# A change to a kernel

A Trainium2 kernel in raw Bass. Each change is traced through the code before it is run; then its result is given, and at the end why.

## The inputs

From the reference program:

~~~python
D_MODEL = 1024
BATCH = 1
SEQ = 256
DEPTH = 2
N_MEM = 256
N_A_LAYERS = DEPTH // 2
N_B_LAYERS = DEPTH - N_A_LAYERS
QBLOCK = 128
TOK_HEADS = 12
HEAD_DIM = 64
MEM_HEADS = 4
MEM_HEAD_DIM = 64
TOK_WIDTH = TOK_HEADS * HEAD_DIM
MEM_WIDTH = MEM_HEADS * MEM_HEAD_DIM
MIX_WIDTH = TOK_WIDTH + MEM_WIDTH
MLA_Q_RANK = 256
MLA_KV_RANK = 128
MLA_NOPE = 64
MLA_ROPE = 32
MLA_V = HEAD_DIM
ROPE_THETA = 10000.0
MLA_IN = MLA_Q_RANK + MLA_KV_RANK + MLA_ROPE + MEM_WIDTH
NSA_GROUPS = 2
NSA_HPG = TOK_HEADS // NSA_GROUPS
NSA_BRANCHES = 3
CMP_LEN = 32
CMP_STRIDE = 16
CMP_HIDDEN = 256
SEL_LEN = 64
SEL_TOPK = 16
WINDOW = 512
NSA_IN = TOK_WIDTH + TOK_HEADS * NSA_BRANCHES + MEM_WIDTH
NSA_KV = NSA_BRANCHES * 2 * NSA_GROUPS * HEAD_DIM
D_FF = 2816
DN_ALPHA = (2 * DEPTH) ** 0.25
DN_BETA = (8 * DEPTH) ** -0.25
LN_EPS = 1e-5
RMS_EPS = 1e-6
NEG = -1e30
FORCE_BONUS = 1e4
N_MIXERS = 2
N_A_LAYERS_2 = (DEPTH + N_MIXERS - 1) // N_MIXERS
N_B_LAYERS_2 = DEPTH // N_MIXERS
def setup_inputs(seed=0):
    out = dict(first_inputs(seed))
    for name, value in second_inputs(seed + 1).items():
        if name != "x":
            out[name + "_2"] = value
    return out
def setup_inputs(seed=0):
    import zlib
    import numpy as np
    out = dict(_drawn_inputs(seed))
    spreads = {}
    factors = {'mla_q_norm_g': 8.0,
     'mla_kv_norm_g': 8.0,
     'cmp_pos': 3.388,
     'cmp_b1': 8.0,
     'norm_g_2': 3.07,
     'hg_norm_g_2': 8.0,
     'lru_b_a_2': 50.492,
     'lru_b_x_2': 36.223,
     'final_g_2': 8.694,
     'lru_conv_b_2': 3.328}
    for name, (base, spread) in spreads.items():
        noise = np.random.default_rng([zlib.crc32(name.encode()), seed]).standard_normal(out[name].shape)
        drawn = base * np.exp(spread * noise) if base else spread * noise
        out[name] = __import__('jax').numpy.asarray(drawn.astype(out[name].dtype))
    for name, factor in factors.items():
        out[name] = (out[name] * factor).astype(out[name].dtype)
    return out
~~~

## The kernel

This version passes the check below. Parts that the changes do not touch are left out, as marked.

~~~python
import math
from contextlib import ExitStack
import numpy as np
import concourse.bass as bass
from concourse import mybir
F32 = mybir.dt.float32
U32 = mybir.dt.uint32
BF16 = mybir.dt.bfloat16
R32 = mybir.dt.float32r
ALU = mybir.AluOpType
ACT = mybir.ActivationFunctionType
AXIS = mybir.AxisListType
P = 128
T = 256
DM = 1024
KC = DM // P
# ... lines 17 to 19 left out
FT = D_FF // P
# ... lines 21 to 24 left out
CMP_LEN, CMP_STRIDE, CMP_HIDDEN = 32, 16, 256
N_CMP = (T - CMP_LEN) // CMP_STRIDE + 1
# ... lines 27 to 30 left out
PEER_HEADS, NKEYS, TOPK = 8, 128, 16
# ... lines 32 to 39 left out
EXPERT_PIECES = NKEYS + 1
STREAM = (
    [("ffn0", 33), ("mla_in", 3), ("mla_up", 3), ("mem0", 3), ("out0", 4), ("ffn1", 33),
     ("nsa_kv", 5), ("cmp", 5), ("ffn2", 33), ("nsa_in", 5), ("mem1", 3), ("out1", 4), ("ffn3", 33),
     ("hg_in", 20), ("hg_out", 4), ("peer_q0", 9), ("experts0", EXPERT_PIECES),
     ("lru_in", 8), ("lru_gates", 4), ("lru_out", 4), ("peer_q1", 9), ("experts1", EXPERT_PIECES)])
N_PIECES = sum(n for _, n in STREAM)
def piece_base(name):
    at = 0
    for part, n in STREAM:
        if part == name:
            return at
        at += n
    raise KeyError(name)
def columns(parts):
    at, where = 0, {}
    for name, n in parts:
# ... lines 57 to 69 left out
FFN_PIECES = 33
# ... lines 71 to 93 left out
def build(nc, stream, ada_in, c_in, xT_in, params_in, consts_in, attn_in, masks_in, out):
    ctx = ExitStack()
    with ctx:
        def sb(name, shape, dt=F32):
            return ctx.enter_context(nc.sbuf_tensor(name, shape, dt))
        semaphores = {}
        def S(name):
            if name not in semaphores:
                semaphores[name] = ctx.enter_context(nc.semaphore(name))
            return semaphores[name]
# ... lines 104 to 108 left out
        xT = sb("xT", [P, KC, T])
# ... lines 110 to 132 left out
                return view.rearrange("p (a b c) -> p a b c", b=shape[1], c=shape[2])
            assert len(shape) == 1
            return view
        class Place:
            def __init__(self, at, end, memory=arena):
                self.at, self.end, self.memory = at, end, memory
            def take(self, *shape):
                at = self.at
                self.at += math.prod(shape)
                assert self.at <= self.end, (self.at, self.end)
                return carve(at, *shape, memory=self.memory)
        LATE = NKEYS * T - 2 * KC * T
        z = carve(LATE, KC, T)
        squares = carve(LATE + KC * T, KC, T)
        std = squares[:, 0, :]
        rstd = squares[:, 1, :]
        n_parts = 8 * HALF + 2 * KC * T + 8 * T
        rounded = nc.alloc_sbuf_tensor_at("rounded", [P, n_parts], F32, offset=arena_at + 4 * GATE_TILES * T)
        parts = Place(0, n_parts, rounded)
        w_high = parts.take(4, HALF)
        early = carve(GATE_TILES * T + parts.at, EARLY, T)
        parts.at += EARLY * T
        src_high = parts.take(KC, T)
        src_low = parts.take(KC, T)
        hid_high = parts.take(4, T)
        hid_low = parts.take(4, T)
        rows_at = Place(GATE_TILES * T + n_parts, NKEYS * T)
        second_rows = rows_at.take(2, GROUP, NKEYS // 2).bitcast(BF16)
        gate_parts = rows_at.take(3, T)
        def rows_in(buffer, at, n):
            half = GROUP * GATE_TILES // 2
            flat = buffer.rearrange("p a t -> p (a t)")[:, at * half:(at + n) * half].bitcast(BF16)
            return flat.rearrange("p (n b c) -> p n b c", b=GROUP, c=GATE_TILES)
        gate_bf16 = second_rows.rearrange("p n b c -> p (n b c)")[:, 0:3 * T].rearrange("p (a t) -> p a t", t=T)
        first_equal = rows_in(gated, 0, 2)
        first_rows = [rows_in(hidden, 0, 2), rows_in(hidden, 2, 2), rows_in(gated, 2, 2)]
        a = Place(0, LATE)
        attn = a.take(N_ATTN)
        masks = a.take(N_MASKS)
        masks_end = a.at
        ksel = a.take(GROUPS, T)
        kwin = a.take(GROUPS, T)
        vsw = a.take(TT, 2 * GROUPS * HD)
        kcmp = a.take(GROUPS, N_CMP)
        vcmp = a.take(GROUPS, HD)
        phase = a.at
        c_lat = a.take(3, T)
        c_sq = a.take(3, T)
# ... lines 181 to 209 left out
        Y = [ctx.enter_context(nc.psum_tensor(f"gather{i}", [P, 512], F32)) for i in range(4)]
        B = [ctx.enter_context(nc.psum_tensor(f"turn{i}", [P, 512], F32)) for i in range(4)]
        piece_loaded = [S(f"piece_loaded{i}") for i in range(SLOTS)]
        piece_done = S("piece_done")
        def mm(out, lhsT, rhs, start, stop):
            return nc.tensor.matmul(out, lhsT, rhs, start=start, stop=stop, skip_group_check=True)
        def arrive(pe, q, turns=0):
# ... lines 217 to 222 left out
        def split_mm(out, q, i, b, k, high, low, start, stop):
            wh = w_high[:, 2 * (i % 2) + b, k * P:(k + 1) * P].bitcast(R32)
            wl = ring_low[:, q % SLOTS, b * HALF + k * P:b * HALF + (k + 1) * P].bitcast(R32)
            xh, xl = high.bitcast(R32), low.bitcast(R32)
            mm(out, wh, xh, start, False)
            mm(out, wh, xl, False, False)
            return mm(out, wl, xh, False, stop)
        def part_base(stage):
            if stage < 4:
                return 2 * FFN_PIECES * stage
            return 8 * FFN_PIECES + (2 * EXPERT_PIECES - EARLY) * (stage - 4) - EARLY
        def project_pair(q, bank, src, ready=None):
            w = slot(q, 2, KC, P)
            for f in range(2):
                for k in range(KC):
                    if f == 0 and ready is not None:
                        ready(k)
                    last = mm(bank[:, f * T:(f + 1) * T], w[:, f, k, :], src[:, k, :], k == 0, k == KC - 1)
            return last
        block = ctx.enter_context(nc.Block())
        @block.sync
# ... lines 244 to 249 stand in the diff
            for q in range(2, SLOTS):
                load(q, q)
            rounds = N_PIECES // SLOTS
            with sp.Fori(1, rounds) as i:
                for s in range(SLOTS):
                    sp.wait_ge(piece_done, i * SLOTS + (s + 1 - SLOTS))
                    load(i * SLOTS + s, s)
            for q in range(rounds * SLOTS, N_PIECES):
                sp.wait_ge(piece_done, q - SLOTS + 1)
                load(q, q % SLOTS)
            for k in range(KC):
                sp.wait_ge(S("output_ready"), k + 1)
                sp.dma_start(out[:, k, :], hT[:, k, :]).then_inc(S("output_stored"), 16)
            sp.wait_ge(S("output_stored"), 16 * KC)
        def ffn_piece(m, kind, n):
            q0 = piece_base(f"ffn{m}")
            if kind == "up":
                return q0 + n if n < 2 else q0 + 2 + 6 * ((n - 2) // 4) + (0, 1, 3, 4)[(n - 2) % 4]
            return q0 + 4 + 6 * (n // 4) + 3 * (n % 4 // 2) if n < 20 else q0 + 32
        def heads_filled(n):
            q0 = piece_base("mla_up")
# ... lines 271 to 299 left out
        def units(m):
# ... lines 301 to 308 left out
            for n, u in enumerate(found):
# ... lines 310 to 312 left out
                u["first"] = before is None or (before["pair"], before["head"], before["tt"]) != group
# ... lines 314 to 373 left out
        def _(pe):
# ... lines 375 to 382 left out
                    if k % 2 == 0:
                        pe.wait_ge(S("squares_ready"), 4 * i + k // 2 + 1)
                    last = mm(B[1][:, 0:T], mean_mat, squares[:, k, :], k == 0, k == KC - 1)
                last.then_inc(S("var_ready"), 1)
            def normed(i):
                return lambda k: pe.wait_ge(S("input_ready"), KC * i + k + 1)
            def ffn(m):
                q0 = piece_base(f"ffn{m}")
                t0 = FT * m
                w0 = part_base(m)
                def half(i, b, turns):
                    pe.wait_ge(S("low_ready"), w0 + 2 * i + b + 1 + 12 * turns)
                def up(i, n, turns=0, first=False):
                    for f in range(2):
                        half(i, f, turns)
                        for k in range(KC):
                            if first and f == 0 and k % 2 == 0:
                                pe.wait_ge(S("source_ready"), 4 * m + k // 2 + 1)
                            last = split_mm(B[n % 4][:, f * T:(f + 1) * T], q0 + i, i, f, k,
# ... lines 402 to 408 stand in the diff
                        for d in range(KC):
# ... lines 410 to 416 stand in the diff
                def body(b, turns, first):
                    up(2, 2, turns)
                    up(3, 3, turns)
                    down(4, 0, t0 + 4 * b, turns, first=first)
                    up(5, 0, turns)
                    up(6, 1, turns)
                    down(7, 2, t0 + 4 * b + 2, turns)
# ... lines 424 to 430 stand in the diff
                    arrive(pe, q0 + i)
                    for f in range(2):
                        for k in range(KC):
                            if i == 0 and f == 0:
                                pe.wait_ge(S("mix_ready"), PAIRS * m + k + 1)
                            last = mm(Y[i][:, f * T:(f + 1) * T], slot(q0 + i, 2, KC, P)[:, f, k, :],
                                      oT[:, k, :], k == 0, k == KC - 1)
                    last.then_inc(piece_done, 1)
            def mem_kv(m, bank_free):
                q0 = piece_base(f"mem{m}")
                memT = slot(q0 + 2, KC, T)
                arrive(pe, q0)
                arrive(pe, q0 + 2)
                bank_free(0)
                project_pair(q0, B[0], memT).then_inc(piece_done, 1)
                arrive(pe, q0 + 1)
                bank_free(1)
                w = slot(q0 + 1, KC, T)
                for s in range(TT):
# ... lines 450 to 453 left out
            def attend(m):
                us, u0 = UNITS[m], UNIT_BASE[m]
                for n in range(len(us) + 3):
# ... lines 457 to 474 left out
                    if n >= 3:
# ... lines 476 to 478 left out
                        if u["pair"] >= 4 and u["first"]:
                            pe.wait_ge(S("mix_ready"), PAIRS * m + u["pair"] - 3)
                        acc = Y[u["pair"] % 4]
                        for s, v in enumerate(u["v"]):
                            last = mm(acc[u["half"]:u["half"] + HD, u["tt"] * P:(u["tt"] + 1) * P], v,
                                      probsT[:, j % 3, s * P:(s + 1) * P],
                                      u["first"] and s == 0, u["last"] and s == len(u["v"]) - 1)
# ... lines 486 to 492 left out
            def mla_projections():
                q0 = piece_base("mla_in")
                for i in range(3):
                    arrive(pe, q0 + i)
                    project_pair(q0 + i, B[i], xT, normed(0) if i == 0 else None).then_inc(piece_done, 1)
# ... lines 498 to 501 left out
                q0 = piece_base("mla_up")
# ... lines 503 to 536 left out
            def shared_keys():
                q0 = piece_base("nsa_kv")
                for i in range(4):
                    arrive(pe, q0 + i)
                    project_pair(q0 + i, B[i], xT, normed(2) if i == 0 else None).then_inc(piece_done, 1)
                arrive(pe, q0 + 4)
                w = slot(q0 + 4, KC, T)
                for s in range(TT):
                    for k in range(KC):
                        last = mm(Y[0][:, s * T:(s + 1) * T], xT[:, k, s * P:(s + 1) * P], w[:, k, :],
                                  k == 0, k == KC - 1)
                last.then_inc(piece_done, 1)
                q0 = piece_base("cmp")
# ... lines 550 to 562 left out
                for k in range(2):
                    mm(Y[1][:, 0:GROUPS * N_CMP], w[:, k, :], cmp_hid[:, 0, k, :], k == 0, k == 1)
                for g in range(GROUPS):
                    for k in range(2):
                        last = mm(Y[2][0:N_CMP, g * HD:(g + 1) * HD],
# ... lines 568 to 570 left out
            def nsa_projections():
                q0 = piece_base("nsa_in")
                for i in range(4):
                    arrive(pe, q0 + i)
                    project_pair(q0 + i, B[i], xT, normed(3) if i == 0 else None).then_inc(piece_done, 1)
                arrive(pe, q0 + 4)
                w = slot(q0 + 4, KC, HEADS * 3)
                for s in range(TT):
                    for k in range(KC):
                        last = mm(Y[0][:, s * 64:s * 64 + HEADS * 3], xT[:, k, s * P:(s + 1) * P],
                                  w[:, k, :], k == 0, k == KC - 1)
                last.then_inc(piece_done, 1)
            def hgrn():
                q0 = piece_base("hg_in")
# ... lines 585 to 589 left out
                for li in range(8):
                    i = li % 4
                    arrive(pe, q0 + 12 + li)
                    if li < 4:
                        w = slot(q0 + 12 + i, KC, T)
                        for s in range(TT):
                            for k in range(KC):
                                last = mm(Y[i][:, s * T:(s + 1) * T], hT[:, k, s * P:(s + 1) * P], w[:, k, :],
                                          k == 0, k == KC - 1)
                    else:
                        pe.wait_ge(S("hg_values"), i + 1)
                        last = project_pair(q0 + 12 + li, Y[i], hT)
# ... lines 602 to 614 left out
                for b4 in range(4):
                    pe.wait_ge(S("hg_gates"), b4 + 1)
                    for j in range(4):
                        hc = 4 * b4 + j
                        other = hc + 1 - 2 * (hc % 2)
                        last = mm(Y[b4][:, j * P:(j + 1) * P], hg_ek[0][:, hc, :], hg_eq[0][:, other, :],
# ... lines 621 to 633 left out
                for b4 in range(4):
                    pe.wait_ge(S("hg_o_squares"), b4 + 1)
                    last = mm(Y[b4][:, :], mean_mat, hg_far[:, 4 * b4:4 * b4 + 4, :].rearrange("p a t -> p (a t)"),
                              True, True)
                    last.then_inc(S("hg_o_sums"), 1)
                q0 = piece_base("hg_out")
                for i in range(4):
                    arrive(pe, q0 + i)
                    for f in range(2):
                        for k in range(KC):
                            if i == 0 and f == 0:
                                pe.wait_ge(S("hg_out_ready"), k + 1)
                            last = mm(Y[i][:, f * T:(f + 1) * T], slot(q0 + i, 2, KC, P)[:, f, k, :],
                                      hT[:, k, :], k == 0, k == KC - 1)
                    last.then_inc(piece_done, 1)
            def lru():
                q0 = piece_base("lru_in")
# ... lines 651 to 655 left out
                q0 = piece_base("lru_gates")
# ... lines 657 to 671 left out
                q0 = piece_base("lru_out")
                for i in range(4):
                    arrive(pe, q0 + i)
                    project_pair(q0 + i, Y[i], lru_out,
                                 (lambda k: pe.wait_ge(S("lru_mixed"), k // 2 + 1)) if i == 0 else None)\
                        .then_inc(piece_done, 1)
            def peer(l):
                q0 = piece_base(f"peer_q{l}")
                def scores(h):
# ... lines 681 to 683 left out
                    for j in range(4):
                        tt, hp = j // 2, 2 * h + j % 2
                        last = mm(Y[h % 4][:, j * P:(j + 1) * P], peer_qT[:, hp, tt * P:(tt + 1) * P],
# ... lines 687 to 701 left out
                q0 = piece_base(f"experts{l}")
# ... lines 703 to 716 left out
                q0 = piece_base(f"experts{l}")
# ... lines 718 to 726 left out
                    with pe.Fori(0, N_GROUPS // 4) as i:
                        for j in range(4):
                            pe.wait_ge(S("first_rows_ready"), i * 4 + (g0 + j + 1))
                            pe.wait_ge(S("low_rows_ready"), i * 4 + (g0 + j + 1))
                            pe.wait_ge(S("gate_rows_stored"), i * 4 + (f0 + j - 2))
                            for k in range(GROUP):
                                for part in range(3):
                                    last = mm(B[j][:, k * GATE_TILES:(k + 1) * GATE_TILES],
                                              second_rows[:, j % 2, k, :], first_rows[part][:, j % 2, k, :],
                                              part == 0, part == 2)
                            last.then_inc(S("gate_rows_filled"), 1)
                    pe.wait_ge(S("gate_rows_stored"), f0 + N_GROUPS)
                def up(n, turns=0):
                    pe.wait_ge(S("low_ready"), w0 + 2 * n + 1 + 24 * turns)
                    for k in range(KC):
                        last = split_mm(B[n % 3][:, 0:T], q0 + n, n, 0, k, src_high[:, k, :], src_low[:, k, :],
                                        k == 0, k == KC - 1)
                    last.then_inc(S("expert_scores"), 1)
                def down_tile(i, b, n, first=False, final=False):
# ... lines 746 to 751 stand in the diff
                    pe.wait_ge(S("expert_hidden"), e0 + n + 12 * turns)
                    down_tile(n, 1, n - 1, final=final).then_inc(piece_done, 2 if n == EARLY + 1 else 1)
                gates(0)
                for n in range(EARLY):
                    i, b = (EARLY + n) // 2, n % 2
                    pe.wait_ge(S("low_ready"), w0 + EARLY + n + 1)
                    pe.wait_ge(S("expert_hidden"), e0 + n + 1)
                    down_tile(i, b, n, first=n == 0)\
                        .then_inc(*((S("half_used"), 1) if b == 0 else (piece_done, 1)))
                for n in range(EARLY, EARLY + 12):
                    up(n)
                    if n > EARLY:
                        down(n)
                with pe.Fori(0, 3) as i:
                    for j in range(12):
                        up(EARLY + 12 + j, i)
                        down(EARLY + 12 + j, i)
                gates(1)
                with pe.Fori(0, 5) as i:
                    for j in range(12):
                        up(GATE_TILES + j, i)
                        down(GATE_TILES + j, i)
                for n in range(NKEYS - 4, NKEYS):
                    up(n)
                    down(n)
                down(NKEYS, final=True)
# ... lines 778 to 809 left out
        def _(act):
            def run(out, in_, func, **kw):
                return nc.scalar.activation(out, in_, func, **kw)
            def norm_roots(i):
                for b in range(4):
# ... lines 815 to 818 left out
                    else:
                        act.wait_ge(*((S("input_ready"), KC * 5 + 2 * b + 2) if i == 6 else
                                      (S("x_ready"), KC * (i - 7) + 2 * b + 2)))
                        run(squares[:, sl, :], xT[:, sl, :], ACT.Square).then_inc(S("squares_ready"), 1)
# ... lines 823 to 825 left out
            def source_high(stage, src, ready):
                for b in range(4):
                    if ready is not None:
                        act.wait_ge(S("input_ready"), KC * ready + 2 * b + 2)
                    sl = slice(2 * b, 2 * b + 2)
                    run(src_high[:, sl, :].bitcast(R32), src[:, sl, :], ACT.Copy).then_inc(S("source_high"), 1)
            def weight_high(q, i, b, turns=0):
                if b == 0:
                    arrive(act, q, turns)
                run(w_high[:, 2 * (i % 2) + b, :].bitcast(R32), ring[:, q % SLOTS, b * HALF:(b + 1) * HALF],
                    ACT.Copy).then_inc(S("high_ready"), 1)
            def ffn(m):
                q0 = piece_base(f"ffn{m}")
                def ada_sum(i, turns):
                    tile = ADA_PER_STAGE * m + i + 6 * turns
                    act.wait_ge(S("ada_products"), tile + 1)
                    prod = ada_prod[:, i % 2, :]
                    run(prod, prod, ACT.Copy, accum_out=mod[:, bass.ds(tile, 1)]).then_inc(S("ada_summed"), 1)
                def step(i, n, turns=0):
                    if m < ADA_STAGES:
                        ada_sum(i, turns)
                    if i + 2 < FFN_PIECES:
                        act.wait_ge(S("half_used"), FFN_PIECES * m + i + 1 + 6 * turns)
                        weight_high(q0 + i + 2, i, 0, turns)
                    act.wait_ge(piece_done, q0 + i + 1 + 6 * turns)
                    if n is not None:
# ... lines 852 to 861 stand in the diff
                    run(c_row, c_row, ACT.Silu).then_inc(S("c_ready"), 1)
                for i in range(2):
                    step(i, i)
                with act.Fori(0, 4) as b:
                    for i, n in zip(range(2, 8), (2, 3, None, 4, 5, None)):
                        step(i, n, b)
                for i, n in zip(range(26, 32), (2, 3, None, 4, 5, None)):
                    step(i, n)
            def mem_evac(m):
                q0 = piece_base(f"mem{m}")
                act.wait_ge(piece_done, q0 + 1)
                run(k_mem[:, :, :], B[0][:, :], ACT.Copy).then_inc(S("mem_ready"), 1)
                act.wait_ge(piece_done, q0 + 3)
                run(v_mem[:, :, :], B[1][:, :], ACT.Copy).then_inc(S("mem_ready"), 1)
            def attend(m):
                us, u0 = UNITS[m], UNIT_BASE[m]
                last = len(us)
                pair = 0
                for n in range(last + 5):
# ... lines 881 to 893 left out
                    if n >= 4 and us[n - 4 if n - 4 < last else last - 1]["closes"] and n - 4 < last:
                        act.wait_ge(S("head_done"), u0 + n - 3)
                        run(oT[:, pair, :], Y[pair % 4][:, 0:T], ACT.Copy).then_inc(S("mix_ready"), 1)
                        pair += 1
                assert pair == PAIRS
            def mla():
                q0 = piece_base("mla_in")
# ... lines 901 to 922 left out
            def shared():
                q0 = piece_base("nsa_kv")
# ... lines 925 to 928 left out
                run(vsw[:, :, :], Y[0][:, :], ACT.Copy).then_inc(S("shared_s"), 1)
                q0 = piece_base("cmp")
# ... lines 931 to 935 left out
                run(kcmp[:, :, :], Y[1][:, 0:GROUPS * N_CMP], ACT.Copy).then_inc(S("shared_s"), 1)
                act.wait_ge(S("vcmp_cleared"), 1)
                run(vcmp[0:N_CMP, :, :], Y[2][0:N_CMP, 0:GROUPS * HD], ACT.Copy).then_inc(S("shared_s"), 1)
            def nsa():
                q0 = piece_base("nsa_in")
# ... lines 941 to 945 left out
                for s in range(TT):
                    run(gate_t[:, s, :], Y[0][:, s * 64:s * 64 + HEADS * 3], ACT.Sigmoid)\
                        .then_inc(S("gates_raw"), 1)
            def hgrn():
                q0 = piece_base("hg_in")
                def take(i):
                    act.wait_ge(piece_done, q0 + i + 1)
                    dst, func = ((hg_bf, ACT.Sigmoid), (hg_bb, ACT.Sigmoid), (hg_q, ACT.Copy))[i // 4]
                    b4 = i % 4
                    run(dst[:, 4 * b4:4 * b4 + 4, :], B[b4][:, :], func).then_inc(S("hg_taken"), 1)
# ... lines 956 to 971 left out
                for li in range(8):
                    i = li % 4
                    act.wait_ge(piece_done, q0 + 13 + li)
                    if li < 4:
                        run(hg_v[:, :, i * T:(i + 1) * T], Y[i][:, :].rearrange("p (s v) -> p s v", s=2), ACT.Copy)\
                            .then_inc(S("hg_values"), 1)
                    else:
                        run(hg_g[:, 2 * i:2 * i + 2, :], Y[i][:, :], ACT.Silu).then_inc(S("hg_gates"), 1)
# ... lines 980 to 987 left out
                for b4 in range(4):
                    act.wait_ge(S("hg_level"), 33 + b4)
                    run(hg_far[:, 4 * b4:4 * b4 + 4, :], Y[b4][:, :], ACT.Copy).then_inc(S("hg_far"), 1)
# ... lines 991 to 996 left out
                for b4 in range(4):
                    act.wait_ge(S("hg_o_sums"), b4 + 1)
                    run(hg_std[:, 4 * b4:4 * b4 + 4, :], Y[b4][:, :], ACT.Sqrt, bias=eps[:, 1:2],
                        scale=float(DM / P)).then_inc(S("hg_o_std"), 1)
            def lru():
# ... lines 1002 to 1005 left out
                q0 = piece_base("lru_in")
# ... lines 1007 to 1015 left out
                q0 = piece_base("lru_gates")
# ... lines 1017 to 1051 left out
            def peer(l):
                source_high(4 + l, hT, 7 + 2 * l)
                q0 = piece_base(f"peer_q{l}")
# ... lines 1055 to 1060 left out
                q0 = piece_base(f"experts{l}")
# ... lines 1062 to 1081 left out
                                .then_inc(S("gate_rows_stored"), 1)
                def tile(n, turns=0):
                    act.wait_ge(S("expert_scores"), (NKEYS - EARLY) * l + n - EARLY + 1 + 12 * turns)
                    run(gated[:, n % 4, :], B[n % 3][:, 0:T], ACT.Gelu_apprx_tanh).then_inc(S("expert_gelu"), 1)
                    if n + 2 < EXPERT_PIECES:
                        weight_high(q0 + n + 2, n, 0, 2 * turns)
                        act.wait_ge(piece_done, q0 + n + 1 + 12 * turns)
                        weight_high(q0 + n + 2, n, 1, 2 * turns)
                gates(0)
                for i in range(EARLY // 2, EARLY):
                    act.wait_ge(S("half_used"), 4 * FFN_PIECES + EARLY // 2 * (l - 1) + i + 1)
                    weight_high(q0 + i + 2, i, 0)
                    act.wait_ge(piece_done, q0 + i + 1)
                    weight_high(q0 + i + 2, i, 1)
                with act.Fori(0, 4) as i:
                    for j in range(12):
                        tile(EARLY + j, i)
                gates(1)
                with act.Fori(0, 5) as i:
                    for j in range(12):
# ... lines 1102 to 1108 stand in the diff
                act.dma_start(dst, src).then_inc(S("loaded"), 16)
            ffn(0)
            act.wait_ge(S("loaded"), 16 * 4)
            norm_roots(0)
            mla()
            mem_evac(0)
            attend(0)
            norm_roots(1)
            ffn(1)
            norm_roots(2)
            shared()
            ffn(2)
            norm_roots(3)
            nsa()
            mem_evac(1)
            attend(1)
            norm_roots(4)
            ffn(3)
            norm_roots(5)
            act.wait_ge(S("lb_shifted"), 1)
            run(lb_t[:, 1, :], lb_t[:, 0, :], ACT.Exp).then_inc(S("lb_exp"), 1)
            norm_roots(6)
            hgrn()
            norm_roots(7)
            peer(0)
            norm_roots(8)
            lru()
            norm_roots(9)
            peer(1)
            norm_roots(10)
        @block.vector
        def _(dve):
            chain = Chain(dve, S("vector_chain"))
            V = nc.vector
            def wide(ap, n):
                return ap.unsqueeze(1).to_broadcast([ap.shape[0], n, ap.shape[1]])
# ... lines 1145 to 1151 stand in the diff
                dve.wait_ge(S("mean_ready"), i + 1)
                for b in range(4):
                    sl = slice(2 * b, 2 * b + 2)
                    V.tensor_tensor(z[:, sl, :], z[:, sl, :], wide(B[0][:, 0:T], 2), ALU.subtract)\
                        .then_inc(S("centered_ready"), 1)
                dve.wait_ge(S("std_ready"), i + 1)
                chain.add(V.reciprocal(rstd, std))
                chain.wait()
                first = chain.n
                for b in range(4):
                    sl = slice(2 * b, 2 * b + 2)
                    chain.add(V.tensor_tensor(z[:, sl, :], z[:, sl, :], wide(rstd, 2), ALU.mult))
                for k in range(KC):
                    chain.wait(first + k // 2 + 1)
                    V.tensor_scalar(xT[:, k, :], z[:, k, :], param("ln_g", KC * i + k),
                                    param("ln_b", KC * i + k), ALU.mult, ALU.add)\
                        .then_inc(S("input_ready"), 1)
            def norm_rms(i):
                dve.wait_ge(S("std_ready"), i + 1)
                chain.add(V.reciprocal(rstd, std))
                chain.wait()
                first = chain.n
                for b in range(4):
                    sl = slice(2 * b, 2 * b + 2)
                    chain.add(V.tensor_tensor(z[:, sl, :], xT[:, sl, :], wide(rstd, 2), ALU.mult))
                for k in range(KC):
                    chain.wait(first + k // 2 + 1)
                    if i < 10:
                        l, n = (i - 6) // 2, (i - 6) % 2
                        shift = 48 * l + 24 * n + k
                        V.tensor_scalar(hT[:, k, :], z[:, k, :], gain[:, i - 6, k:k + 1],
                                        mod[:, shift:shift + 1], ALU.mult, ALU.add)\
                            .then_inc(S("input_ready"), 1)
                    else:
                        V.tensor_scalar(hT[:, k, :], z[:, k, :], param("final_g", k), None, ALU.mult)\
                            .then_inc(S("output_ready"), 1)
            def residual(r, ready):
# ... lines 1189 to 1195 stand in the diff
                        .then_inc(S("x_ready"), 1)
            def source_low(stage, src):
                for b in range(4):
                    dve.wait_ge(S("source_high"), 4 * stage + b + 1)
                    sl = slice(2 * b, 2 * b + 2)
                    V.tensor_tensor(src_low[:, sl, :].bitcast(R32), src[:, sl, :], src_high[:, sl, :],
                                    ALU.subtract).then_inc(S("source_ready"), 1)
            def weight_low(stage, q, i, b, turns=0, loop=6):
                cols = slice(b * HALF, (b + 1) * HALF)
                dve.wait_ge(S("high_ready"), part_base(stage) + 2 * i + b + 1 + 2 * loop * turns)
                V.tensor_tensor(ring_low[:, q % SLOTS, cols].bitcast(R32), ring[:, q % SLOTS, cols],
                                w_high[:, 2 * (i % 2) + b, :], ALU.subtract).then_inc(S("low_ready"), 1)
            def hidden_parts(n4, n, full, high, ready):
                dve.wait_ge(S(full), n + 1)
                V.tensor_copy(hid_high[:, n4, :].bitcast(R32), hidden[:, n4, :]).then_inc(S(high), 1)
                dve.wait_ge(S(high), n + 1)
                V.tensor_tensor(hid_low[:, n4, :].bitcast(R32), hidden[:, n4, :], hid_high[:, n4, :],
                                ALU.subtract).then_inc(S(ready), 1)
            def ffn(m):
                q0 = piece_base(f"ffn{m}")
                def step(i, n, turns=0):
                    if i + 2 < FFN_PIECES:
                        weight_low(m, q0 + i + 2, i + 2, 0, turns)
                    if n is not None:
                        tile = FT * m + n + 4 * turns
                        dve.wait_ge(S("gate_ready"), tile + 1)
                        V.scalar_tensor_tensor(hidden[:, n % 4, :], B[n % 4][:, T:2 * T], 0.5,
                                               gated[:, n % 4, :], ALU.mult, ALU.mult)\
                            .then_inc(S("hidden_full"), 1)
# ... lines 1225 to 1234 stand in the diff
                with dve.Fori(0, 4) as b:
                    for i, n in zip(range(2, 8), (2, 3, None, 4, 5, None)):
                        step(i, n, b)
                for i, n in zip(range(26, 32), (18, 19, None, 20, 21, None)):
                    step(i, n)
            def mla():
                q0 = piece_base("mla_in")
                r = slice(HD, HD + ROPE)
                sw = slice(HD + ROPE, P)
                dve.wait_ge(piece_done, q0 + 1)
                V.tensor_copy(c_lat[:, 0:2, :], B[0][:, :].rearrange("p (a t) -> p a t", t=T))\
                    .then_inc(S("latent_ready"), 1)
                dve.wait_ge(piece_done, q0 + 2)
                V.tensor_copy(c_lat[:, 2, :], B[1][:, 0:T]).then_inc(S("latent_ready"), 1)
                cos, sin = attn_const("rope_k", T)[r, :], attn_const("rope_k", T)[sw, :]
                chain.add(V.tensor_tensor(rope_t[r, 0, :], B[1][sw, T:2 * T], sin, ALU.mult))
                chain.add(V.tensor_tensor(rope_t[r, 1, :], B[1][r, T:2 * T], cos, ALU.mult))
                chain.wait()
                chain.add(V.tensor_tensor(rope_t[r, 2, :], rope_t[r, 0, :], rope_t[r, 1, :], ALU.add))
# ... lines 1254 to 1301 left out
            def shared():
                q0 = piece_base("nsa_kv")
# ... lines 1304 to 1311 left out
                for j in range(2):
                    for r in range(16):
                        end = 2 * r + CMP_STRIDE * (N_CMP - 1) + 1
                        V.tensor_scalar(cmp_in[:, j, r, :].rearrange("p (g n) -> p g n", n=N_CMP),
                                        z2[:, 2 * j:2 * j + 2, 2 * r:end:CMP_STRIDE],
# ... lines 1317 to 1347 left out
            def hgrn():
                q0 = piece_base("hg_in")
# ... lines 1350 to 1438 left out
            def lru():
# ... lines 1440 to 1460 left out
                first = chain.n
                for j in range(CONV_W):
                    for k in range(KC):
# ... lines 1464 to 1469 left out
                        chain.wait(first + KC * (j - 1) + k + 1)
# ... lines 1471 to 1509 left out
            def peer(l):
                source_low(4 + l, hT)
                for h in range(8):
                    sets = slice(2 * h, 2 * h + 2)
                    dve.wait_ge(S("peer_s_filled"), 8 * l + h + 1)
                    V.tensor_copy(peer_s[:, :, sets, :],
                                  Y[h % 4][:, :].rearrange("p (tt a k) -> p tt a k", tt=TT, k=NKEYS))\
# ... lines 1517 to 1580 left out
                q0 = piece_base(f"experts{l}")
# ... lines 1582 to 1608 left out
                def tile(n, turns=0):
                    dve.wait_ge(S("expert_gelu"), (NKEYS - EARLY) * l + n - EARLY + 1 + 12 * turns)
                    weigh(n, gated[:, n % 4, :], turns)
                    if n + 2 < EXPERT_PIECES:
                        for b in range(2):
                            weight_low(4 + l, q0 + n + 2, n + 2, b, turns, 12)
                gates(0)
                dve.wait_ge(S("gate_rows_stored"), (2 * N_GROUPS + 3) * l + 3 + N_GROUPS)
                for n in range(4):
                    weigh(n, early[:, n, :])
                for n in range(EARLY):
                    i, b = (EARLY + n) // 2 + 2, n % 2
                    weight_low(4 + l, q0 + i, i, b)
                    if n + 4 < EARLY:
                        weigh(n + 4, early[:, n + 4, :])
                with dve.Fori(0, 4) as i:
                    for j in range(12):
                        tile(EARLY + j, i)
                gates(1)
                with dve.Fori(0, 5) as i:
                    for j in range(12):
# ... lines 1630 to 1668 stand in the diff
            def load(m, i, b, turns=0):
                pool.dma_start(ada_w[:, b, :], ada_in[ADA_PER_STAGE * m + i + 2 * turns])\
                    .then_inc(S(f"ada_loaded{b}"), 16)
            def tile(m, i, more, turns=0):
                count = ADA_PER_STAGE * m + i + 2 * turns
                pool.wait_ge(S(f"ada_loaded{i % 2}"), 16 * (ADA_PER_STAGE * m // 2 + i // 2 + 1) + 16 * turns)
                if m > 0 or i >= 2:
                    pool.wait_ge(S("ada_summed"), count - 1)
                nc.gpsimd.tensor_tensor(ada_prod[:, i % 2, :], ada_w[:, i % 2, :], c_row, ALU.mult)\
                    .then_inc(S("ada_products"), 1)
                if more:
                    pool.wait_ge(S("ada_products"), count + 1)
                    load(m, i + 2, i % 2, turns)
            for m in range(ADA_STAGES):
                if m > 0:
                    pool.wait_ge(S("high_ready"), part_base(m) + 1)
                else:
                    pool.wait_ge(S("x_loaded"), 16)
                pool.dma_start(c_row, c_in).then_inc(S("c_loaded"), 16)
# ... lines 1688 to 1720 left out
    half = ROPE // 2
# ... lines 1722 to 1757 left out
def lay_out(i):
    stream = np.zeros((N_PIECES, P, PIECE), np.float32)
    def put(name, pieces):
        q = piece_base(name)
        for n, a in enumerate(pieces):
            stream[q + n] = a.reshape(P, PIECE)
    for m in range(2 * DEPTH):
# ... lines 1765 to 1767 left out
        down = w_down.reshape(FT // 2, 2, P, DM).transpose(0, 2, 1, 3)
        order = [gu[0], gu[1]]
        for b in range(5):
            n = 4 * b + 2
            order += [gu[n], gu[n + 1], down[2 * b], gu[n + 2], gu[n + 3], down[2 * b + 1]]
        put(f"ffn{m}", order + [down[10]])
# ... lines 1774 to 1816 left out
    for l in range(DEPTH):
        keys = i["peer_keys_2"][l].reshape(16, NKEYS, P).transpose(2, 0, 1)
        put(f"peer_q{l}", [keys] + list(pieces_of(i["peer_w_q_2"][l])))
        q = piece_base(f"experts{l}")
        half = PIECE // 2
# ... lines 1822 to 1860 left out
~~~

## The check

Each version is built for the chip and then run in the instruction-level simulator with its race detector on. The run must end, and the outputs must be finite and agree with the reference within bounds. A version can fail by a data race, a semaphore race, a deadlock, NaN or inf, wrong values, a read of memory that it has not written, or a refusal by the build. The simulator fills memory that was never written with NaN and refuses most reads of bytes that still belong to an earlier tile.

## Change 1, to the kernel above

~~~diff
--- before.py
+++ after.py
@@ -244,6 +244,7 @@
         def _(sp):
             def load(q, s):
                 sp.dma_start(ring[:, s, :], stream[q]).then_inc(piece_loaded[s], 16)
+            sp.dma_start(xT[:, :, :], xT_in).then_inc(S("x_loaded"), 16)
             load(0, 0)
             load(1, 1)
             sp.wait_ge(S("x_loaded"), 16)
@@ -402,7 +403,20 @@
                                             src_high[:, k, :], src_low[:, k, :],
                                             k == 0, k == KC - 1)
                         last.then_inc(*((S("half_used"), 1) if f == 0 else (piece_done, 1)))
-                def down(i, n, tile, turns=0, first=False, final=False):
+                def last_down(i, n, tile):
+                    for j in range(2):
+                        pe.wait_ge(S("hidden_ready"), tile + j + 1)
+                        half(i, j, 0)
+                    for d in range(KC):
+                        for j in range(2):
+                            last = split_mm(Y[d // 2][:, d % 2 * T:(d % 2 + 1) * T], q0 + i, i, j, d,
+                                            hid_high[:, (n + j) % 4, :], hid_low[:, (n + j) % 4, :],
+                                            False, j == 1)
+                            if d == KC - 1 and j == 0:
+                                last.then_inc(S("half_used"), 1)
+                        if d % 2 == 1:
+                            last.then_inc(*((S("bank_summed"), 1) if d < KC - 1 else (piece_done, 1)))
+                def down(i, n, tile, turns=0, first=False):
                     for j in range(2):
                         pe.wait_ge(S("hidden_ready"), tile + j + 1)
                         half(i, j, turns)
@@ -410,7 +424,7 @@
                             last = split_mm(Y[d // 2][:, d % 2 * T:(d % 2 + 1) * T], q0 + i, i, j, d,
                                             hid_high[:, (n + j) % 4, :],
                                             hid_low[:, (n + j) % 4, :], first and j == 0 and d % 2 == 0,
-                                            final and j == 1)
+                                            False)
                         last.then_inc(*((S("half_used"), 1) if j == 0 else (piece_done, 1)))
                 up(0, 0, first=True)
                 up(1, 1)
@@ -424,7 +438,7 @@
                 body(0, 0, True)
                 with pe.Fori(1, 5) as b:
                     body(b, b, False)
-                down(32, 20, t0 + 20, final=True)
+                last_down(32, 20, t0 + 20)
             def mixer_out(m):
                 q0 = piece_base(f"out{m}")
                 for i in range(4):
@@ -746,6 +760,8 @@
                     for d in range(KC):
                         last = split_mm(Y[d // 2][:, d % 2 * T:(d % 2 + 1) * T], q0 + i, i, b, d,
                                         hid_high[:, n % 4, :], hid_low[:, n % 4, :], first and d % 2 == 0, final)
+                        if final and d % 2 == 1 and d < KC - 1:
+                            last.then_inc(S("bank_summed"), 1)
                     return last
                 def down(n, turns=0, final=False):
                     pe.wait_ge(S("low_ready"), w0 + 2 * n + 2 + 24 * turns)
@@ -852,10 +868,12 @@
                         run(gated[:, n % 4, :], B[n % 4][:, 0:T], ACT.Silu).then_inc(S("gate_ready"), 1)
                     if i + 2 < FFN_PIECES:
                         weight_high(q0 + i + 2, i, 1, turns)
+                if m == 0:
+                    source_high(m, xT, None)
                 for i in range(2):
                     for b in range(2):
                         weight_high(q0 + i, i, b)
-                    if i == 0:
+                    if i == 0 and m > 0:
                         source_high(m, xT, (None, 1, 2, 4)[m])
                 if m < ADA_STAGES:
                     act.wait_ge(S("c_loaded"), 16 * (m + 1))
@@ -1102,7 +1120,6 @@
                         tile(GATE_TILES + j, i)
                 for n in range(NKEYS - 4, NKEYS):
                     tile(n)
-            act.dma_start(xT[:, :, :], xT_in).then_inc(S("x_loaded"), 16)
             act.wait_ge(S("x_loaded"), 16)
             for dst, src in ((params[:, :], params_in), (consts[:, :], consts_in),
                              (attn[:, :], attn_in), (masks[:, :], masks_in)):
@@ -1145,7 +1162,7 @@
             def norm(i, ready):
                 for b in range(4):
                     sl = slice(2 * b, 2 * b + 2)
-                    dve.wait_ge(piece_done, ready[b])
+                    dve.wait_ge(*ready[b])
                     V.scalar_tensor_tensor(z[:, sl, :], xT[:, sl, :], ALPHA,
                                            Y[b][:, :].rearrange("p (a t) -> p a t", t=T), ALU.mult, ALU.add)\
                         .then_inc(S("z_ready"), 1)
@@ -1189,7 +1206,7 @@
                 l, n = r // 2, r % 2
                 for k in range(KC):
                     if k % 2 == 0:
-                        dve.wait_ge(piece_done, ready[k // 2])
+                        dve.wait_ge(*ready[k // 2])
                     at = 48 * l + 24 * n + 16 + k
                     V.scalar_tensor_tensor(xT[:, k, :], Y[k // 2][:, k % 2 * T:(k % 2 + 1) * T],
                                            mod[:, at:at + 1], xT[:, k, :], ALU.mult, ALU.add)\
@@ -1225,10 +1242,12 @@
                         hidden_parts(n % 4, tile, "hidden_full", "hidden_high", "hidden_ready")
                     if i + 2 < FFN_PIECES:
                         weight_low(m, q0 + i + 2, i + 2, 1, turns)
+                if m == 0:
+                    source_low(m, xT)
                 for i in range(2):
                     for b in range(2):
                         weight_low(m, q0 + i, i, b)
-                    if i == 0:
+                    if i == 0 and m > 0:
                         source_low(m, xT)
                 for i in range(2):
                     step(i, i)
@@ -1630,39 +1649,40 @@
                         tile(GATE_TILES + j, i)
                 for n in range(NKEYS - 4, NKEYS):
                     tile(n)
-            def end(name, n):
-                return [piece_base(name) + n] * 4
+            def end(name, n, stage):
+                return ([(S("bank_summed"), 3 * stage + b + 1) for b in range(3)]
+                        + [(piece_done, piece_base(name) + n)])
             def steps(name):
-                return [piece_base(name) + b + 1 for b in range(4)]
+                return [(piece_done, piece_base(name) + b + 1) for b in range(4)]
             ffn(0)
             dve.wait_ge(S("loaded"), 16 * 4)
-            norm(0, end("ffn0", 33))
+            norm(0, end("ffn0", FFN_PIECES, 0))
             mla()
             attend(0)
             norm(1, steps("out0"))
             ffn(1)
-            norm(2, end("ffn1", 33))
+            norm(2, end("ffn1", FFN_PIECES, 1))
             shared()
             ffn(2)
-            norm(3, end("ffn2", 33))
+            norm(3, end("ffn2", FFN_PIECES, 2))
             nsa()
             attend(1)
             norm(4, steps("out1"))
             ffn(3)
-            norm(5, end("ffn3", 33))
+            norm(5, end("ffn3", FFN_PIECES, 3))
             adaptive()
             norm_rms(6)
             hgrn()
             residual(0, steps("hg_out"))
             norm_rms(7)
             peer(0)
-            residual(1, end("experts0", EXPERT_PIECES))
+            residual(1, end("experts0", EXPERT_PIECES, 4))
             norm_rms(8)
             lru()
             residual(2, steps("lru_out"))
             norm_rms(9)
             peer(1)
-            residual(3, end("experts1", EXPERT_PIECES))
+            residual(3, end("experts1", EXPERT_PIECES, 5))
             norm_rms(10)
         @block.gpsimd
         def _(pool):
~~~

### Trace

1. Hunks in order.
- sync: a load of `xT` raising `x_loaded` moves to the front of the SP queue.
- PE `ffn`: new `last_down(i, n, tile)`, with d outside and j inside, banks `Y[0..3]`, semaphores `half_used`, `bank_summed`, `piece_done`.
- PE `down`: `final` goes, stop becomes `False`.
- PE: the call becomes `last_down(32, 20, t0 + 20)`.
- PE experts `down_tile`: `bank_summed` is raised at d = 1, 3, 5 when `final`.
- ACT `ffn`: for m = 0, `source_high` goes before `weight_high`.
- ACT: its own `xT` load goes.
- DVE `norm`, `residual`: `dve.wait_ge(*ready[b])`, a semaphore and value pair per bank.
- DVE `ffn`: for m = 0, `source_low` goes before `weight_low`.
- DVE tail: `end(name, n, stage)` gives three `bank_summed` waits and one `piece_done`; `steps` gives pairs.

2. Input load. Can anyone read `xT` early? ACT keeps `act.wait_ge(S("x_loaded"), 16)` before `ffn(0)`, so `source_high(0, xT, None)` follows the load. DVE reads `xT` only after `dve.wait_ge(S("source_high"), 4 * stage + b + 1)`, which follows that. SP waits for 16 and gpsimd waits for 16. There is one DMA of 16, and the ACT one is deleted, so the count stays 16. Closed.

3. Reorder for m = 0. ACT raises `source_high` 1..4, then `high_ready` 1..4; DVE takes `source_high` first, then `high_ready`. PE's first `up` waits `low_ready` 1 and then `source_ready` 1, 2, 3, 4. No engine in this group waits on something placed behind its own stalled instruction: ACT's eight copies need only `x_loaded` and the arrival of pieces 0 and 1, which SP issues first. The totals are unchanged. Closed.

4. Counts in `last_down` at m = 0. `hidden_ready` is awaited to 21 and 22, `low_ready` to w0 + 2·32 + 1 = 65 and 66. For d = 0: j = 0 then j = 1 into `Y[0][:, 0:256]`; d = 1 into `Y[0][:, 256:512]`, and then the j = 1 matmul raises `bank_summed` to 1. d = 3 gives 2 and d = 5 gives 3. At d = 7, the j = 0 matmul raises `half_used`, and the j = 1 matmul raises `piece_done`. `last` is a different instruction for each, so no increment is doubled. One `half_used` and one `piece_done` for piece 32, as before.

5. Start flags. All of `last_down` passes start `False`. Bits of the four banks were set by earlier `down` pieces, since `first and j == 0 and d % 2 == 0` starts each bank at d even and the odd d columns follow. The Trainium skill's PSUM page says a matmul without the clearing flag adds where the bit is set. The sum is therefore kept. Stop has no effect on the hardware by that page. Closed.

6. `bank_summed` totals. ffn stages 0..3 give 3 each: 12. The experts' last tile, `down(NKEYS, final=True)`, gives d = 1, 3, 5: values 13..15 for l = 0 and 16..18 for l = 1. DVE waits at stage 4 are 12 + 1..3 and at stage 5 are 15 + 1..3. PE alone raises it, in completion order. Closed.

7. PSUM. DVE reads `Y[0]` at `bank_summed` 1, while PE writes `Y[1]`. Then `Y[1]` at 2, while PE is at d = 4 or later in `Y[2]`. The banks are different, so there is no collision. Closed.

8. What else does DVE touch in `norm` at that moment? `V.scalar_tensor_tensor(z[:, sl, :], xT[:, sl, :], ALPHA, ...)` writes `z`. Formerly this was behind `piece_done` at 33, so after all of PE's reads. Now b = 0, 1, 2 run while PE is still in piece 32. Where does `z` lie?

9. Constants by the code. The expert loops cover EARLY..EARLY+12, then 3·12, then GATE_TILES, then 5·12, then NKEYS − 4 = 124. So GATE_TILES = 124 − 60 = 64 and EARLY = 64 − 48 = 16. `slot(q, 2, KC, P)` and `b * HALF + k * P` with 8 values of k give HALF = 1024. `n_parts` = 8·1024 + 2·8·256 + 8·256 = 14336 floats.

10. Layout in floats of the arena. `z` = `carve(LATE, KC, T)` with LATE = 128·256 − 2·8·256 = 28672, so 28672..30720. `rounded` starts at byte `arena_at + 4 * GATE_TILES * T`, float 16384. Inside it: `w_high` 0..4096; `early` 4096..8192; `src_high` 8192..10240; `src_low` 10240..12288; `hid_high` 12288..13312; `hid_low` 13312..14336. In the arena `hid_high` is therefore 28672..29696 and `hid_low` is 29696..30720. The body of `carve` is partly left out, but `early` is carved at `GATE_TILES * T + parts.at` to fill the gap that `parts` skips, which fixes the same origin for both.

11. So `z[:, k, :]` for k = 0..3 is exactly `hid_high[:, k, :]`, and for k = 4..7 it is `hid_low[:, k - 4, :]`. Which rows does `last_down` read? n = 20: (20 + 0) % 4 = 0 and (20 + 1) % 4 = 1. It reads `hid_high[:, 0..1]` and `hid_low[:, 0..1]`, that is the bytes of `z` rows 0, 1, 4, 5.

12. Is anything between them? With `bank_summed` = 1, PE has finished d = 0 and d = 1 and has 6·2·3 = 36 matmuls left, each of which uses those hidden rows as the moving operand. DVE's only wait for b = 0 is `(S("bank_summed"), 1)`. It then writes `z[:, 0:2, :]`, the very `hid_high` rows 0 and 1. Its b = 2 wait is `bank_summed` 3, still before d = 6 and 7; it writes `z[:, 4:6, :]`, the `hid_low` rows 0 and 1. DVE queue order does not bind PE, and the earlier `dve.wait_ge(S("loaded"), 16 * 4)` does not concern PE. Nothing orders the write after the reads. On top of that, the remaining matmuls would take overwritten operands.

13. Could `residual` have the same fault? It writes `xT[:, k, :]`, which is `sb("xT", ...)`, outside the arena. PE's expert tiles read `src_high`, `hid_high` and weights, not `xT`. ACT's squares then go to 30720..32768, beyond `hid_low`. `z` is rewritten in `norm_rms` only after `std_ready`, whose sums stand on PE after its last tile. This place is sound.

14. Weighing. Counts, banks and the early load hold. The one fault is met at `norm(0)`, the first use: `z` rows 0 and 1 are written while PE still reads `hid_high` 0 and 1 for d = 2..7. Wrong sums would be the later consequence, but with the race detector on the unordered write and read should be reported first. The forecast is a data race in SBUF.

Verdict before the run: it fails with a data race (chance of passing: 3 in 100).

### Result

The version read memory that it had not written, or went out of bounds.

~~~text
RuntimeError: Attempt to read data for sbuf tensor rounded_50 (id: 18) accessed memory that's potentially conflicting with
  - arena (line 98, 
~~~

## Trying a fix

Steps 11 and 12 found it: `rounded_50` holds `hid_high` and `hid_low`, which the early `z` writes cover through `arena` (line 98, after which the message is cut). A repair must keep `z` off live operands; swapping source and hidden parts puts it over the finished `src_low` and keeps the bank waits.

~~~diff
--- before.py
+++ after.py
@@ -153,8 +153,8 @@
         early = carve(GATE_TILES * T + parts.at, EARLY, T)
         parts.at += EARLY * T
+        hid_high = parts.take(4, T)
+        hid_low = parts.take(4, T)
         src_high = parts.take(KC, T)
         src_low = parts.take(KC, T)
-        hid_high = parts.take(4, T)
-        hid_low = parts.take(4, T)
         rows_at = Place(GATE_TILES * T + n_parts, NKEYS * T)
         second_rows = rows_at.take(2, GROUP, NKEYS // 2).bitcast(BF16)
~~~

`z` and `src_low` now both cover floats 28672..30720. PE last reads `src_low` in an `up`, before `last_down` raises `bank_summed`, so early writes are ordered. The total stays 14336 and no count changes. `source_low` rewrites that area only after `source_high`, which follows the norm's reads. The risk is a left-out scratch buffer that likely shares the old hidden place and now meets source rows still in use. Chance of passing: 77 in 100.

The patched version passed the check.

The run confirms that moving the hidden parts ahead of the source parts ends the refused read, and that nothing in the left-out lines, such as the scratch buffer which the forecast guessed at, makes it fail the check. Whether such a buffer exists cannot be read from the printed code. The patched version was not run on a chip. The patch cures the fault: `z` now covers `src_low`, which PE finishes reading in `up`, before `last_down`. No wait was added, so all the `bank_summed` waits stay. The printed code shows no other place to mend.

## Why change 1 failed

The deciding rule is the check's: the simulator refuses most reads of bytes that belong to another tile. Before the change, the wait of `norm` on `piece_done` for piece 32 put every write of `z` behind PE's last read of the hidden rows, so the shared bytes were harmless.

A chip could give wrong sums too: the Trainium skill's page "Trainium Architecture — The Big Picture" calls unsynced concurrent access to the same memory a real hazard, and the later sums could use `z` values (not run).

The trace in hindsight. Steps 8 to 12 reach the real cause, and their arithmetic recounts correctly, the 36 matmuls included. The error is in step 14: "with the race detector on the unordered write and read should be reported first". That ranking was assumed. Step 10 had already established that `z` is carved from the arena while `hid_high` comes from `rounded`, made by `nc.alloc_sbuf_tensor_at("rounded", ...)` over the same bytes. They are two tensors sharing memory, so a refused read was a named candidate in the check, and it was never weighed against the race.

Step 13 is right that `residual` is free of this fault, and the patched version, which leaves the bank-wise waits of `residual` in place, passes.

To carry over. When a completion wait is split so that a consumer starts earlier, recheck what its output overlays as well as what it reads. Where the overlay goes through two separately allocated tensors, weigh a refused read against a data race.
